# A change to a kernel

A Trainium2 kernel in Tile. Each change is traced through the code before it is run; then its result is given, and at the end why.

## The inputs

From the reference program:

~~~python
D_MODEL = 1024
BATCH = 1
SEQ = 256
DEPTH = 2
CHUNK = 64
N_META = 16
EPS = 1e-6
GLA_HEADS = 4
GLA_DV = D_MODEL // 2 // GLA_HEADS
GLA_DK = GLA_DV // 2
GLA_LOWRANK = 16
GLA_TAU = 16.0
FOX_DH = 64
FOX_HEADS = D_MODEL // 2 // FOX_DH
Q_BLOCK = 128
FORGET_BIAS_INIT = 4.0
D_FF = 128 * (-(-8 * D_MODEL // (3 * 128)))
CONV_W = 3
GLA_WIDTH = GLA_HEADS * GLA_DV
FOX_WIDTH = FOX_HEADS * FOX_DH
MIX_WIDTH = GLA_WIDTH + FOX_WIDTH
IN_SIZES = (GLA_HEADS * GLA_DK, GLA_HEADS * GLA_DK, GLA_WIDTH, GLA_WIDTH, GLA_LOWRANK,
            FOX_WIDTH, FOX_WIDTH, FOX_WIDTH, FOX_HEADS)
N_IN = sum(IN_SIZES)
DEPTH_2 = 1
ATTN_HEADS = 8
ATTN_KV_HEADS = 2
ATTN_HEAD_DIM = 64
Q_PER_KV = ATTN_HEADS // ATTN_KV_HEADS
WINDOW = 128
ATTN_BLOCK = WINDOW
ATTN_WIDTH = ATTN_HEADS * ATTN_HEAD_DIM
KV_WIDTH = ATTN_KV_HEADS * ATTN_HEAD_DIM
HGRN_HEADS = 4
HGRN_KEY_DIM = 128
HGRN_VAL_DIM = 128
HGRN_WIDTH = HGRN_HEADS * HGRN_VAL_DIM
HGRN_KEY_WIDTH = HGRN_HEADS * HGRN_KEY_DIM
def setup_inputs(seed=0):
    out = dict(first_inputs(seed))
    for name, value in second_inputs(seed + 1).items():
        if name != "x":
            out[name + "_2"] = value
    return out
def setup_inputs(seed=0):
    import zlib
    import numpy as np
    out = dict(_drawn_inputs(seed))
    spreads = {}
    factors = {'gla_norm': 2.797,
     'ln1_pre_2': 4.45,
     'ln1_post_2': 8.0,
     'ln2_post_2': 36.013,
     'attn_sinks_2': 21.648,
     'attn_out_norm_2': 5.398,
     'hgrn_lb_2': 8.0,
     'hgrn_out_norm_2': 8.0,
     'b_router_group_2': 3.673,
     'b_router_expert_2': 6.757}
    for name, (base, spread) in spreads.items():
        noise = np.random.default_rng([zlib.crc32(name.encode()), seed]).standard_normal(out[name].shape)
        drawn = base * np.exp(spread * noise) if base else spread * noise
        out[name] = __import__('jax').numpy.asarray(drawn.astype(out[name].dtype))
    for name, factor in factors.items():
        out[name] = (out[name] * factor).astype(out[name].dtype)
    return out
~~~

## The kernel

This version passes the check below. Parts that the changes do not touch are left out, as marked.

~~~python
from contextlib import ExitStack
import concourse.bass as bass
import concourse.tile as tile
from concourse import mybir
from concourse._compat import with_exitstack
F32 = mybir.dt.float32
F32R = mybir.dt.float32r
BF = mybir.dt.bfloat16
I32 = mybir.dt.int32
U32 = mybir.dt.uint32
AF = mybir.ActivationFunctionType
OP = mybir.AluOpType
AX = mybir.AxisListType
PSUM = bass.MemoryType.PSUM
# ... lines 15 to 17 left out
EPS = 1e-6
# ... lines 19 to 27 left out
def kernel_body(ctx: ExitStack, tc: tile.TileContext, a: dict, out: bass.AP, dump=None):
# ... lines 29 to 65 left out
    def x_load(c, eng):
        ks = slice(2 * c, 2 * c + 2)
        eng.dma_start(hT[:, ks], a["xT"][:, ks])
# ... lines 69 to 81 left out
    act.activation(ready, ready, AF.Copy)
    w_au = const1.tile([16, 2, 256], F32)
    W = {"q": [], "next": 0, "tiles": {}, "from": {}}
    def wsm_load(l, eng):
# ... lines 86 to 88 left out
        eng.dma_start(wsp, a["w_narrow"][l])
        W["tiles"][l, "sm"] = wsm, wsp
    def wsm_copy(l):
        wsm, wsp = W["tiles"][l, "sm"]
# ... lines 93 to 95 left out
        W["tiles"][l, "sm"] = wsm.rearrange("p k m -> p (k m)")
# ... lines 97 to 100 left out
    nhalf = const.tile([128, 16], F32)
    dve.memset(nhalf, -0.5)
# ... lines 103 to 107 left out
    def stream_add(key, ap, parts=1):
        W["q"].append((key, ap, parts))
    def stream_load(pl):
        if W["next"] == len(W["q"]):
            return
        key, ap, parts = W["q"][W["next"]]
# ... lines 114 to 119 left out
        W["tiles"][key] = v
        W["from"][key] = pl
        W["next"] += 1
    def stream_done(key):
        del W["tiles"][key]
        stream_load(W["from"].pop(key))
    P = {"seq": [], "next": 0, "out": {}, "half": [], "used": 0, "pool": 4, "cap": 1 << 30}
# ... lines 127 to 129 left out
    def piece_high(limit):
        while P["next"] < min(len(P["seq"]), limit, P["cap"]):
            i = P["next"]
            key, half = P["seq"][i]
            v = W["tiles"][key]
# ... lines 135 to 138 left out
            act.activation(wh, src, AF.Copy)
            P["half"].append((i, key, half, kk, src, wh))
            P["next"] += 1
    def piece_low():
        for i, key, half, kk, src, wh in P["half"]:
            wl = split.tile([128, 8, 128], F32R, name="wl", tag="wl", bufs=SPLITS)[:, :kk]
            eng = pool if i == 0 or i % P["pool"] == P["pool"] - 1 else dve
            eng.tensor_tensor(wl, src, wh.bitcast(F32), op=OP.subtract)
# ... lines 147 to 156 left out
    def piece_mm(po, piece, x, ks, tsl, first, last, off=0, late=False):
# ... lines 158 to 213 left out
    def expert_src(n, x):
# ... lines 215 to 217 left out
        def src():
            e = nc.values_load(W["order"][0:1, x - FIXED:x - FIXED + 1], engines=[mybir.EngineType.SP], min_val=FIXED,
# ... lines 220 to 222 left out
    for group in GROUPS:
        for some in (group[:2], group[2:]) if group is GROUPS[-1] else (group,):
# ... lines 225 to 235 left out
    def split_x(src, g, n=NT):
        xh, xl = xslot("xh"), xslot("xl")
        act.activation(xh[:, :n], src, AF.Copy, scale=g)
        dve.scalar_tensor_tensor(xl[:, :n], src, g, xh[:, :n].bitcast(F32), op0=OP.mult, op1=OP.subtract)
        return xh, xl
    def sq_acc(acc, src, first):
        if first:
            act.activation(acc, src, AF.Square)
        else:
            sq = slot("tmp", 4)[:, :acc.shape[1]]
            act.activation(sq, src, AF.Square)
            dve.tensor_tensor(acc, acc, sq, op=OP.add)
    def rms_cols(acc, n):
# ... lines 249 to 254 left out
        dve.tensor_scalar(xx[:, :m], pm, EPS, None, op0=OP.add)
        pool.tensor_tensor(r3[:, :m], xx[:, :m], nhalf[:, :m], op=OP.pow)
        return r3, offs
    def spread(r3, offs, n, pl=None):
# ... lines 259 to 262 left out
        act.activation(rbc[:, :n], pr, AF.Copy)
# ... lines 264 to 271 left out
    v = W["tiles"][key][:, 0:1024].rearrange("p (k m) -> p k m", m=128)
# ... lines 273 to 275 left out
    for k in range(8):
        xs.append(split_x(hT[:, k], col("attn_norm", k)))
        if k in (1, 4):
            hs = slice(0, 4) if k == 1 else slice(4, 8)
            act.activation(wh[:, hs], v[:, hs], AF.Copy)
# ... lines 281 to 286 left out
    def squares():
        for g in range(2):
            sq = slots.tile([128, 4, NT], F32, name="sq", tag=("fvt", "gvt")[g], bufs=1)
            act.activation(sq, hT[:, 4 * g:4 * g + 4], AF.Square)
# ... lines 291 to 294 left out
    before = const.tile([128, 128], BF)
# ... lines 296 to 325 left out
        dve.tensor_scalar(before, jp, 0.0, None, op0=OP.is_gt)
# ... lines 327 to 335 left out
    def later_setup():
# ... lines 337 to 343 left out
        act.activation(th, cols("c_2"), AF.Exp, scale=-1.0)
# ... lines 345 to 366 left out
    def ada_step(half, *at_):
# ... lines 368 to 372 left out
        for q in range(2):
            v = W["tiles"]["ada", i][:, half * 1024 + q * 512:half * 1024 + q * 512 + 512]
            to = modT[:, o:o + 1] if q else sm((128, 1), "modp", 4)
            dve.tensor_tensor_reduce(out=v, in0=v, in1=crow[q], scale=1.0, scalar=acc_, op0=OP.mult, op1=OP.add,
                                     accum_out=to)
# ... lines 378 to 406 left out
    def token_major(tag, chunks, meta, m, meta_bank=at_bank):
        vt = slots.tile([128, 2, 512], F32, name=tag, tag=tag, bufs=1)
        vm = slots.tile([m, 512], F32, name=tag + "m", tag=tag + "m", bufs=1)
        for i in range(2):
# ... lines 411 to 414 left out
            if i == 0:
                act.activation(vt[:, i], pf, AF.Copy)
# ... lines 417 to 421 left out
        act.activation(vm, p.rearrange("p a b -> p (a b)"), AF.Copy)
        return vt, vm
    for l in range(2):
# ... lines 425 to 438 left out
        def fox():
# ... lines 440 to 445 left out
            def logits(j, i):
# ... lines 447 to 457 left out
                for p in range(2):
# ... lines 459 to 461 left out
                    act.activation(e[:, :nk, p], lgs[p], AF.Exp, bias=mx, accum_out=den[i][:, h:h + 1])
            def turn(j, i):
# ... lines 464 to 467 left out
                for p in range(2):
# ... lines 469 to 473 left out
                    if p == 0:
                        act.activation(pm, pt[:32, 2], AF.Copy)
# ... lines 476 to 486 left out
            def norm(i):
# ... lines 488 to 490 left out
                act.activation(sq[:n], o.rearrange("p a b -> p (a b)"), AF.Square)
# ... lines 492 to 496 left out
                dve.tensor_scalar(f[:n, 2], f[:n, 2], EPS, None, op0=OP.add)
                pool.tensor_tensor(f[:n, 3], f[:n, 2], nhalf[:n, :8], op=OP.pow)
# ... lines 499 to 529 left out
            def meta2(e):
# ... lines 531 to 534 left out
                act.activation(pm, pt, AF.Copy)
# ... lines 536 to 568 left out
            while obs[2] is None:
                yield
            yield
            for c in range(4):
# ... lines 573 to 579 left out
                act.activation(mh, pt, AF.Copy, scale=g)
# ... lines 581 to 583 left out
        def gla_k():
# ... lines 585 to 587 left out
            for p in range(2):
# ... lines 589 to 593 left out
                act.activation(dB[p], dB[p], AF.Exp, scale=1.0 / 16)
                act.activation(dec[:, p], Bc[p][:, 79:272:64], AF.Exp, scale=1.0 / 16)
# ... lines 596 to 611 left out
            for i in range(2):
                act.activation(kd[i][:, :256], pt[:, i].rearrange("p a b -> p (a b)"), AF.Copy)
            act.activation(kdm, ptm.rearrange("p a b -> p (a b)"), AF.Copy)
# ... lines 615 to 642 left out
        def gla_o():
# ... lines 644 to 647 left out
            for par in range(2):
# ... lines 649 to 660 left out
                act.activation(sq, po.rearrange("p a b c -> p (a b c)"), AF.Square)
                act.activation(sqm, pm.rearrange("p a b -> p (a b)"), AF.Square)
# ... lines 663 to 670 left out
                dve.tensor_scalar(f[:, 0], f[:, 0], 1.0 / 128, EPS, op0=OP.mult, op1=OP.add)
                pool.tensor_tensor(f[:, 1], f[:, 0], nhalf[:, :6], op=OP.pow)
# ... lines 673 to 679 left out
        def gla_out(c):
# ... lines 681 to 688 left out
            act.activation(mh, t, AF.Copy)
# ... lines 690 to 701 left out
        def log_gates():
# ... lines 703 to 714 left out
            act.activation(ez, ez, AF.Exp, scale=-1.0)
# ... lines 716 to 739 left out
        def gr_out(t):
            th = slot("tmp", 4, name="th")
            act.activation(th, t, AF.Tanh, scale=0.5)
# ... lines 743 to 760 left out
        for n, _ in IN_TILES:
            for half in range(2):
# ... lines 763 to 789 left out
                if ts is TT and T0:
# ... lines 791 to 804 left out
        def out_1(m, po):
# ... lines 806 to 808 left out
            act.activation(xh[:, :NN], hT[:, m, T0:], AF.Copy, scale=g)
            sq = acc if m == 0 else slot("tmp", 4)
            act.activation(sq[:, :NN], hT[:, m, T0:], AF.Square)
# ... lines 812 to 819 left out
        for j, half in OUT_ORDER:
            tick()
            ks = (0, 1, 2, 3) if half else (4, 5, 6, 7)
            while any(mix[k] is None for k in ks):
# ... lines 824 to 841 left out
        def conv_1(po, c, st):
# ... lines 843 to 849 left out
            act.activation(t, hs[:, D0:NN], AF.Identity, bias=conv_bias(l, c), scale=conv_col(l, 2, c))
# ... lines 851 to 866 left out
        def conv_4(g, c, st):
# ... lines 868 to 870 left out
            act.activation(mh[:, :NO], g, AF.Copy)
# ... lines 872 to 906 left out
        def down_1(m, po):
# ... lines 908 to 915 left out
            act.activation(xh[:, :n], src, AF.Copy, scale=g)
            xs.append((xh, xl))
            sq = [acc if m == 0 else slot("tmp", 4)]
            act.activation(sq[0][:, :NO], hT[:, m, D1:], AF.Square)
            if l == 1:
                sq.append(acc2 if m == 0 else slot("tmp", 4))
                act.activation(sq[1][:, :NO], src, AF.Square, scale=col("final_norm", m))
# ... lines 923 to 940 left out
    if dump is not None and dump.shape[0] == 8:
# ... lines 942 to 954 left out
    dve.tensor_scalar(xx[:, 0:2], pm[:, 0:2], EPS, None, op0=OP.add)
    dve.scalar_tensor_tensor(xx[:, 2:4], xx[:, 0:2], EPS, pm[:, 2:4], op0=OP.mult, op1=OP.add)
    pool.tensor_tensor(rr, xx, nhalf[:, :4], op=OP.pow)
# ... lines 958 to 993 left out
    def setup2():
# ... lines 995 to 1024 left out
        for q in range(2):
# ... lines 1026 to 1028 left out
            act.activation(arow[:, 4 * q:4 * q + 4], pt, AF.Copy)
            yield
        for q in range(2):
# ... lines 1032 to 1036 left out
            for i in range(2):
                act.activation(xv[:, i, 4 * q:4 * q + 4], xt[q, i], AF.Copy, scale=rr[:, i:i + 1])
# ... lines 1039 to 1046 left out
    def gates():
# ... lines 1048 to 1067 left out
        for s_ in halves:
            act.activation(EMB[:, s_], B[:, s_], AF.Exp, scale=-1.0)
# ... lines 1070 to 1079 left out
        for i in range(2):
# ... lines 1081 to 1083 left out
            act.activation(ket[0][:, i], pt, AF.Copy, scale=par[:, 0:1])
# ... lines 1085 to 1099 left out
    def head(h):
# ... lines 1101 to 1105 left out
        act.activation(vt, pt, AF.Copy)
# ... lines 1107 to 1115 left out
        act.activation(S[:, 0], pu[0][:, 0], AF.Copy)
# ... lines 1117 to 1135 left out
    def hgrn_norm():
# ... lines 1137 to 1139 left out
        for i in range(2):
            sq = c1("sq", 2, (512,), F32)
            act.activation(sq, H["o"][i].rearrange("p a b -> p (a b)"), AF.Square)
            f = sm((128, 2, 4), "hf")
            dve.tensor_reduce(f[:, 0], sq.rearrange("p (a b) -> p a b", a=4), axis=AX.X, op=OP.add)
            dve.tensor_scalar(f[:, 0], f[:, 0], 1.0 / 128, EPS, op0=OP.mult, op1=OP.add)
            pool.tensor_tensor(f[:, 1], f[:, 0], nhalf[:, :4], op=OP.pow)
# ... lines 1147 to 1154 left out
        for h in range(4):
# ... lines 1156 to 1164 left out
            act.activation(mh[:, A2], t, AF.Copy, scale=g)
# ... lines 1166 to 1171 left out
    def swa():
# ... lines 1173 to 1179 left out
        def logits(i, j):
# ... lines 1181 to 1192 left out
            for g in range(2):
                h = 4 * g + j
                act.activation(e[:, g, :nk], lg[g], AF.Exp, bias=nm[:, g:g + 1], accum_out=den[i][:, h:h + 1])
            st[i, j] = e
        def turn(i, j):
# ... lines 1198 to 1205 left out
            if i:
                dve.tensor_copy(pT[:, 0], pt[:, 0])
                act.activation(pT[:, 1], pt[:, 1], AF.Copy)
# ... lines 1209 to 1216 left out
        def norm(i, s_):
# ... lines 1218 to 1225 left out
            elif s_ == 1:
                dve.tensor_tensor(ons[i], po[i], den[i][:, :, None].to_broadcast([128, 8, 64]), op=OP.mult)
                sq = c1("sq", 2, (512,), F32)
                act.activation(sq, ons[i].rearrange("p a b -> p (a b)"), AF.Square, accum_out=f[:, 0:1])
                dve.tensor_scalar(f[:, 1:2], f[:, 0:1], 1.0 / 512, EPS, op0=OP.mult, op1=OP.add)
                pool.tensor_tensor(f[:, 2:3], f[:, 1:2], nhalf[:, :1], op=OP.pow)
            else:
                act.activation(ons[i], ons[i], AF.Copy, scale=f[:, 2:3])
# ... lines 1234 to 1252 left out
    def swa_out(c):
# ... lines 1254 to 1261 left out
        act.activation(mh[:, A2], pt, AF.Copy, scale=g)
# ... lines 1263 to 1272 left out
    def proj_out(kind, h, po):
# ... lines 1274 to 1287 left out
        elif kind in ("h", "g"):
# ... lines 1289 to 1292 left out
            act.activation(th[:, A2], t[:, A2], AF.Tanh, scale=0.5)
# ... lines 1294 to 1313 left out
    def values(vT):
# ... lines 1315 to 1318 left out
        act.activation(H["sv"], pt, AF.Copy)
# ... lines 1320 to 1336 left out
        at(1, proj_out, kind, h, po, first=u != 1)
# ... lines 1338 to 1343 left out
    def out_mm(k, i, piece, ds=(0, 1)):
# ... lines 1345 to 1347 left out
        for x, w in ((mh, wh), (mh, wl), (ml, wh)):
            for d in ds:
                pe.matmul(pm[i][d], x[:, ti], w[:, d], start=k == 0 and x is mh and w is wh,
                          stop=k == 7 and x is ml, skip_group_check=True)
    pieces = []
    swa_out(1)
    for k in range(8):
        tick()
        while mix2[k] is None:
# ... lines 1357 to 1371 left out
    ss = sm((128, 2, 8), "ss", 1)
    pl = [bank("o%d" % i, 1, (128, 64)) for i in range(2)]
    lgt = keep.tile([128, 2, 64], F32, name="lgt")
    tt = {}
# ... lines 1376 to 1381 left out
    def mean_sq(i, d, c, src):
        sq = c1("sq", 2, (512,)).rearrange("p (a b) -> p a b", a=4)
        act.activation(sq, src, AF.Square, accum_out=ss[:, i, c + d:c + d + 1])
    def post_r(i, c, first):
        if first:
            dve.tensor_scalar(ss[:, i, c:c + 1], ss[:, i, c:c + 1], 1024 * EPS, None, op0=OP.add)
            return
        dve.tensor_scalar(ss[:, i, c + 2:c + 3], ss[:, i, c:c + 1], ss[:, i, c + 1:c + 2], 1.0 / 1024, op0=OP.add,
                          op1=OP.mult)
        pool.tensor_tensor(ss[:, i, c + 3:c + 4], ss[:, i, c + 2:c + 3], nhalf[:, :1], op=OP.pow)
    def sq_1(i, d):
        mean_sq(i, d, 0, pm[i][d].rearrange("p (a b) -> p a b", a=4))
    def gain_1(i, d):
        tt[i, d] = w2k("tt")
        dve.tensor_tensor(tt[i, d], pm[i][d], arow[:, 4 * d:4 * d + 4].rearrange("p a b -> p (a b)"), op=OP.mult)
    def sum_2(i, d):
        xd = xv[:, i, 4 * d:4 * d + 4]
        dve.scalar_tensor_tensor(xd, tt[i, d].rearrange("p (a b) -> p a b", a=4), ss[:, i, 3:4], xd, op0=OP.mult,
# ... lines 1400 to 1402 left out
    def post_3(i, d, eng):
# ... lines 1404 to 1407 left out
        if eng is act:
            act.activation(o, pt, AF.Copy)
# ... lines 1410 to 1417 left out
    def decide(i):
        ev = lgt[:, i, 8:40]
        dve.scalar_tensor_tensor(lgt[:, i], pl[i], ss[:, i, 7:8], lrow, op0=OP.mult, op1=OP.add)
# ... lines 1421 to 1443 left out
    post_r(0, 0, True), post_r(0, 0, False)
# ... lines 1445 to 1456 left out
    post_r(1, 0, True), post_r(0, 4, True), post_r(0, 4, False)
    sq_1(1, 1)
    post_r(1, 0, False)
# ... lines 1460 to 1472 left out
    post_r(1, 4, True)
    for _ in range(3):
        next(chains[0])
    post_r(1, 4, False)
# ... lines 1477 to 1481 left out
    if dump is not None and dump.shape[0] == 2:
# ... lines 1483 to 1496 left out
    def onehots(p):
# ... lines 1498 to 1500 left out
        if p == 0:
            for i in range(2):
                for s in range(n):
                    dve.tensor_scalar(PR[p][:, i, m * s:m * s + m], it[:, 1, 0:m], pos[:, i, x0 + s:x0 + s + 1],
                                      ss[:, i, 7:8], op0=OP.is_equal, op1=OP.mult)
# ... lines 1506 to 1510 left out
        for i in range(2) if p else ():
            r = ss[:, i, 7:8]
            if i:
                act.activation(PR[p][:, i], PQ[p][:, i].bitcast(F32), AF.Copy, scale=r)
# ... lines 1515 to 1517 left out
    def gather(p, q, tag="g"):
# ... lines 1519 to 1522 left out
        for c in range(4):
# ... lines 1524 to 1527 left out
            else:
                act.activation(XG[p][:, k], pg[:, c], AF.Identity, bias=bb, scale=g)
# ... lines 1530 to 1544 left out
    def gate_up(p, between):
        n_ = len(GROUPS[p])
        m = 128 // n_
        pg = b3("gu", 1)
        sg = c3("sg", 1, (256,))
        for s0 in range(0, n_, 2) if p == LAST else (0,):
            some = range(s0, s0 + 2 if p == LAST else n_)
            for c0, n in ((0, "gate"), (256, "up")):
                for k in range(8):
                    for s in some:
                        pe.matmul(pg[m * s:m * s + m, c0:c0 + 256], XG[p][:, k, m * s:m * s + m],
                                  W["tiles"][3, n, GROUPS[p][s]][:, k * 256:k * 256 + 256], start=k == 0, stop=k == 7,
                                  skip_group_check=True)
                    if (n, k) in between:
                        between[n, k]()
                for s in some:
                    stream_done((3, n, GROUPS[p][s]))
            r = slice(m * some[0], m * some[-1] + m)
            act.activation(sg[r], pg[r, 0:256], AF.Silu)
            dve.tensor_tensor(sg[r], sg[r], pg[r, 256:512], op=OP.mult)
            if p == LAST:
                last_down(s0, sg)
        return sg
    def down_1(sg):
        pt = b3("dn", 2, (2, 128))
        for f in range(2):
            pe.transpose(pt[:, f], sg[:, f * 128:(f + 1) * 128], ident)
        hm = c3("hm", 1, (2, 128))
        dve.tensor_copy(hm, pt)
        return hm
    def down_products(p, hm):
        m = 128 // len(GROUPS[p])
        def products(pd, group, c0, c1):
            pd = pd.rearrange("p (a b) -> p a b", b=256)
            for f in range(2):
                for s in group:
                    r = slice(m * s, m * s + m)
                    w = W["tiles"][3, "down", GROUPS[p][s]].rearrange("p (q f m) -> p q f m", q=4, f=2)
                    pe.matmul(pd[r], hm[:, f, r], w[:, c0 // 256:c1 // 256, f], start=f == 0, stop=f == 1,
                              skip_group_check=True)
        return products
    def down_parts(p, pd, c0, c1):
        if p not in YG:
            YG[p] = c3("yh", 1, (1024,), F32R), c3("yl", 1, (1024,), F32R)
        yh, yl = YG[p]
        act.activation(yh[:, c0:c1], pd, AF.Copy, scale=WS[p])
        dve.scalar_tensor_tensor(yl[:, c0:c1], pd, WS[p], yh[:, c0:c1].bitcast(F32), op0=OP.mult, op1=OP.subtract)
    def down_2(p, hm):
        products = down_products(p, hm)
        for d in range(2):
            pd = b3("dn", 2)
            products(pd, range(len(GROUPS[p])), d * 512, d * 512 + 512)
            down_parts(p, pd, d * 512, d * 512 + 512)
        for x in GROUPS[p]:
            stream_done((3, "down", x))
    last = {}
    def last_down(s0, sg):
        p = LAST
        if s0 == 0:
            scatter(p - 1)
            pt = b3("g", 1, (2, 128))
            for f in range(2):
                pe.transpose(pt[:, f, 0:64], sg[0:64, f * 128:(f + 1) * 128], ident[0:64, 0:64])
            hm = c3("hm", 1, (2, 128))
            dve.tensor_copy(hm[:, :, 0:64], pt[:, :, 0:64])
            pd = [b3("dn", 2) for _ in range(2)]
            last["pd"] = [pd[q // 2][:, q % 2 * 256:q % 2 * 256 + 256] for q in range(4)]
            last["products"] = down_products(p, hm)
            last["hm"] = hm
            for q in range(4):
                last["products"](last["pd"][q], range(2), q * 256, q * 256 + 256)
            return
        hm, pd = last["hm"], last["pd"]
        pt = b3("g", 1, (4, 128))
        keep_warm(14, pt[:, 3])
        for f in range(2):
            pe.transpose(pt[:, f], sg[:, f * 128:(f + 1) * 128], ident)
        dve.tensor_copy(hm[:, :, 64:128], pt[:, 0:2, 64:128])
        keep_warm(6, pt[:, 3])
        for q in range(4):
            last["products"](pd[q], (2,), q * 256, q * 256 + 256)
        for q in range(4):
            last["products"](pd[q], (3,), q * 256, q * 256 + 256)
# ... lines 1628 to 1635 stand in the diff
        for c in some:
            i, d = c // 2, c % 2
            if q is not None and d != q // 2:
                continue
            r = slice(0, 512) if q is None else slice(q % 2 * 256, q % 2 * 256 + 256)
            for n, part in enumerate(YG[p]):
                pe.matmul(y[i][d][:, r], PT[p][:, i * 128:(i + 1) * 128], part[:, d * 512 + r.start:d * 512 + r.stop],
                          start=p == 0 and n == 0, stop=p == LAST and n == 1, skip_group_check=True)
    y = [[b3("y%d%d" % (i, d), 1) for d in range(2)] for i in range(2)]
    pr = b3("gu", 1, (3, 32))
    pe.matmul(pr[:, 0], before, am[:, 0], start=True, stop=True)
    pe.matmul(pr[:, 1], onesb, am[:, 0], start=True, stop=False)
    pe.matmul(pr[:, 1], before, am[:, 1], start=False, stop=True)
    pe.matmul(pr[:, 2], onesb, am[:, 0], start=True, stop=False)
    pe.matmul(pr[:, 2], onesb, am[:, 1], start=False, stop=True)
    keep_warm(18, b3("dn", 2, (128,)))
    gx = c3("gx", 1, (2, 4))
    dve.tensor_tensor(gx, gl[:, :, 0:4], gm[:, :, 0:1].to_broadcast([128, 2, 4]), op=OP.subtract)
    wt = c3("wt", 1, (5, 2))
    dve.tensor_tensor(wt[:, 1], em[:, :, 1], em[:, :, 0], op=OP.subtract)
    pos, posA = c3("pos", 1, (2, 32)), c3("posA", 1, (2, 32))
    dve.scalar_tensor_tensor(pos, pr[:, 0:2], 1.0, am, op0=OP.add, op1=OP.mult)
    onehots(0)
    NV = 32 - FIXED
    key = c3("key", 1, (32,))[:, 0:NV]
    dve.scalar_tensor_tensor(key, pr[:, 2, FIXED:32], 32.0, it[:, 0, FIXED:32], op0=OP.mult, op1=OP.subtract)
    proc = c3("proc", 1, (32,))
    W["order"] = c3("order", 1, (NV,), I32)
    rank = c3("rank", 1, (NV,))
    def ranks(step):
        sq_ = [128, NV, NV]
        cmp = t3.tile(sq_, F32, name="cmp", tag="yh" if step else "yl", bufs=1) if step < 2 else W["cmp"]
        if step == 0:
            dve.tensor_tensor(cmp, key[:, None, :].to_broadcast(sq_), key[:, :, None].to_broadcast(sq_), op=OP.is_gt)
            dve.tensor_reduce(rank, cmp, axis=AX.X, op=OP.add)
        elif step == 1:
            dve.tensor_tensor(cmp, rank[:, None, :].to_broadcast(sq_), it[:, 0, 0:NV, None].to_broadcast(sq_),
                              op=OP.is_equal)
            dve.tensor_tensor(cmp, cmp, it[:, 0, None, FIXED:32].to_broadcast(sq_), op=OP.mult)
            W["cmp"] = cmp
        else:
            order = c3("key", 1, (32,))[:, 0:NV]
            dve.tensor_reduce(order, cmp, axis=AX.X, op=OP.add)
            dve.tensor_copy(W["order"], order)
    act.activation(gx, gx, AF.Exp)
    act.activation(wt[:, 1], wt[:, 1], AF.Exp)
    act.activation(ready, ready, AF.Silu)
    ranks(0)
    gather(0, 0)
    ranks(1)
    gather(0, 1, "dn")
    ranks(2)
    onehots(1)
    dve.tensor_reduce(wt[:, 0], gx, axis=AX.X, op=OP.add)
    dve.scalar_tensor_tensor(wt[:, 2], wt[:, 1], 1.0, wt[:, 0], op0=OP.add, op1=OP.mult)
    dve.reciprocal(wt[:, 3], wt[:, 2])
    dve.tensor_tensor(wt[:, 4], wt[:, 3], wt[:, 1], op=OP.mult)
    wf, wA = c3("wf", 1, (2, 32)), c3("wA", 1, (2, 32))
    w2 = c3("w2", 1, (2, 32, 2), F32R)
    t4 = c3("t4", 1, (2, 2, 32))
    def over_both(o, hot, v):
        for j in range(2):
            dve.tensor_tensor(t4[:, j], hot[:, j], v[:, j, :, None].to_broadcast([128, 2, 32]), op=OP.mult)
        dve.tensor_tensor(o, t4[:, 0], t4[:, 1], op=OP.add)
    def two_parts(c, w):
        dve.tensor_copy(w2[:, :, c, 0], w[:, :, c])
        dve.tensor_tensor(w2[:, :, c, 1], w[:, :, c], w2[:, :, c, 0].bitcast(F32), op=OP.subtract)
    over_both(wf, oh, wt[:, 3:5])
    two_parts(slice(0, FIXED), wf)
    def by_rank():
        dve.tensor_copy(proc[:, 0:FIXED], it[:, 0, 0:FIXED])
        dve.tensor_scalar(proc[:, FIXED:32], rank, float(FIXED), None, op0=OP.add)
        pi, pv = c3("pi", 1, (2, 2)), c3("pv", 1, (2, 2))
        for src, o in ((proc[:, None, None, :].to_broadcast([128, 2, 2, 32]), pi),
                       (pos[:, None].to_broadcast([128, 2, 2, 32]), pv)):
            dve.tensor_tensor(t4, oh, src, op=OP.mult)
            dve.tensor_reduce(o, t4, axis=AX.X, op=OP.add)
        ohA = c3("sg", 1, (2, 2, 32))
        for j in range(2):
            dve.tensor_tensor(ohA[:, j], it[:, 0:1, 0:32].to_broadcast([128, 2, 32]),
                              pi[:, j, :, None].to_broadcast([128, 2, 32]), op=OP.is_equal)
        over_both(posA, ohA, pv)
        over_both(wA, ohA, wt[:, 3:5])
        two_parts(slice(FIXED, 32), wA)
        dve.tensor_scalar(t4[:, 0, :, 0:WIDE], posA[:, :, 0:WIDE], -64.0, 0.0, op0=OP.add, op1=OP.max)
        dve.tensor_scalar(t4[:, 0, :, WIDE:32], posA[:, :, WIDE:32], -32.0, 0.0, op0=OP.add, op1=OP.max)
        mx = c3("mxo", 1, (1,))
        dve.tensor_reduce(mx, t4[:, 0], axis=AX.XY, op=OP.max)
        return mx
    over = c3("over", 1, (1,), I32)
    def most_over(mx):
        pt = b3("g", 1, (128,))
        pe.transpose(pt[0:1, :], mx, ident)
        dve.tensor_reduce(over[0:1], pt[0:1, :], axis=AX.X, op=OP.max)
    def dense():
        room = raw_tile(*R1)
        cap, wov = c3("key", 1, (32,)), c3("wA", 1, (2, 32))
        dve.tensor_scalar(cap, proc, WIDE - 0.5, 32.0, op0=OP.is_lt, op1=OP.mult)
        dve.tensor_scalar(cap, cap, 32.5, None, op0=OP.add)
        dve.tensor_tensor(wov, pos, cap[:, None].to_broadcast([128, 2, 32]), op=OP.is_gt)
        dve.tensor_tensor(wov, wov, wf, op=OP.mult)
        for i in range(2):
            h2T = t3.tile([128, 8, 128], F32, name="h2T", tag="xg%d" % (1 - LAST % 2), bufs=1)
            for k in range(8):
                z = t3.tile([128, 128], F32, name="z", tag="sg", bufs=1)
                pz = b3("g", 1, (128,))
                dve.tensor_scalar(z, xv[:, i, k], ss[:, i, 7:8], None, op0=OP.mult)
                pe.transpose(pz, z, ident)
                act.activation(h2T[:, k], pz, AF.Identity, bias=mod(3)[:, k:k + 1], scale=gains[:, 2, k:k + 1])
            with tc.For_i(0, 32, 1) as e:
                wc = c3("wc", 1, (1,))
                dve.tensor_copy(wc[:, :, None], wov[:, i:i + 1, bass.ds(e, 1)])
                pg = b3("dn", 2)
                for n, c0 in (("gate", 0), ("up", 256)):
                    sp.dma_start(room, a["w_exp_%s_2" % n][bass.ds(e, 1)].rearrange("e p m -> (e p) m"))
                    for k in range(8):
                        pe.matmul(pg[:, c0:c0 + 256], h2T[:, k], room[:, k * 256:k * 256 + 256], start=k == 0,
                                  stop=k == 7, skip_group_check=True)
                sp.dma_start(room, a["w_exp_down_2"][bass.ds(e, 1)].rearrange("e p m -> (e p) m"))
                wd = room.rearrange("p (q f m) -> p q f m", q=4, f=2)
                sg = c3("sg", 1, (256,))
                act.activation(sg, pg[:, 0:256], AF.Silu)
                dve.scalar_tensor_tensor(sg, sg, wc, pg[:, 256:512], op0=OP.mult, op1=OP.mult)
                pt = b3("g", 1, (2, 128))
                for f in range(2):
                    pe.transpose(pt[:, f], sg[:, f * 128:(f + 1) * 128], ident)
                hm = c3("hm", 1, (2, 128))
                dve.tensor_copy(hm, pt)
                for d in range(2):
                    for f in range(2):
                        pe.matmul(y[i][d].rearrange("p (a b) -> p a b", b=256), hm[:, f], wd[:, 2 * d:2 * d + 2, f],
                                  start=False, stop=False, skip_group_check=True)
    def last_sq(i, d):
        if "fin" not in W:
            W["fin"], W["res"] = [raw_tile(*R1).rearrange("p (d m) -> p d m", d=4) for _ in range(2)]
        act.activation(W["fin"][:, 2 * i + d], y[i][d], AF.Square, accum_out=ss[:, i, d:d + 1])
# ... lines 1772 to 1784 stand in the diff
        if p == LAST:
            most = nc.values_load(over[0:1, 0:1], min_val=0, max_val=256)
            with tc.If(most > 0):
                dense()
            gbrow = t3.tile([128, 8, 128], F32, name="gbrow", tag="xg%d" % (1 - p % 2), bufs=1)
            for q in range(2):
                pt = b3("g", 1, (4, 128))
                for c in range(4):
                    pe.transpose(pt[:, c], gains[:, 3, 4 * q + c:4 * q + c + 1].to_broadcast([128, 128]), ident)
                act.activation(gbrow[:, 4 * q:4 * q + 4], pt, AF.Copy)
        between = {}
        if 0 < p < LAST:
            onehots(p + 1)
            between = {("gate", 7): lambda: gather(p + 1, 0), ("up", 3): lambda: gather(p + 1, 1)}
        sg = gate_up(p, between)
        if p == LAST:
            break
        if p:
            scatter(p - 1, range(3))
        else:
            places(0), gather(1, 0, "dn")
        hm = down_1(sg)
        if p:
            scatter(p - 1, range(3, 4))
        if p == 1:
            mx = by_rank()
        if p == 0:
            gather(1, 1)
        elif p < LAST:
            places(p + 1)
        down_2(p, hm)
        if p == 0:
# ... lines 1817 to 1831 stand in the diff
        k = w.shape[0] // 128
        return w.reshape(k, 128, 2, 128).transpose(1, 2, 0, 3).reshape(128, k * 256)
    def chunks(w):
        return w.reshape(-1, 128, w.shape[1]).transpose(1, 0, 2).reshape(128, -1)
    o = {"xT": chunks(np.concatenate([v["meta_tokens"], v["x"][0]]).T).reshape(128, 8, NT)}
    w = v["w_in"]
    o["w_in"] = np.stack([np.stack([halves(w[l][:, c:c + 256]) for _, c in IN_TILES]) for l in range(2)])
    o["w_narrow"] = np.stack([chunks(np.concatenate([w[l][:, 1536:1552], w[l][:, 3088:3096]], 1)).reshape(128, 8, 24)
                              for l in range(2)])
    w = v["w_out"].reshape(2, 2, 512, 1024)[:, ::-1].reshape(2, 1024, 1024)
    o["w_out"] = np.stack([np.stack([chunks(w[l][:, j * 256:j * 256 + 256]) for j in range(4)]) for l in range(2)])
    w = v["w_up"]
    o["w_up"] = np.stack([np.stack([halves(w[l][:, j * 256:j * 256 + 256]) for j in range(22)]) for l in range(2)])
    w = v["w_down"]
    o["w_down"] = np.stack([np.stack([np.concatenate([halves(w[l][a:b, j * 256:j * 256 + 256])
                                                      for a, b in ((0, 1024), (1024, 2048), (2048, 2816))], 1)
                                      for j in range(4)]) for l in range(2)])
    w = v["w_in_2"][0]
    q = w[:, 0:512].reshape(1024, 2, 4, 64).transpose(0, 2, 1, 3).reshape(1024, 512)
    w = np.concatenate([q, w[:, 512:]], 1)
    o["w_in_2"] = np.stack([halves(w[:, j * 256:j * 256 + 256]) for j in IN2_TILES])
    o["w_out_2"] = np.stack([chunks(v["w_out_2"][0][j * 256:j * 256 + 256]) for j in range(4)])
    for n in ("gate", "up"):
        w = v["w_exp_%s_2" % n][0]
        o["w_exp_%s_2" % n] = np.ascontiguousarray(w.reshape(32, 8, 128, 256).transpose(0, 2, 1, 3)).reshape(32, 128, 2048)
    w = v["w_exp_down_2"][0]
    o["w_exp_down_2"] = np.ascontiguousarray(w.reshape(32, 2, 128, 4, 256).transpose(0, 2, 3, 1, 4)).reshape(32, 128, 2048)
    w = np.zeros((1024, 64), np.float32)
    w[:, 0:4], w[:, 8:40] = v["w_router_group_2"][0], v["w_router_expert_2"][0]
    o["w_router"] = chunks(w).reshape(128, 8, 64)
    o["w_alpha_up"] = v["w_alpha_up"]
    o["w_ada"] = v["w_ada_2"][0].T.reshape(24, 2, 128, 1024).transpose(0, 2, 1, 3).reshape(24, 128, 2048)
    bf = np.zeros((128, 2), np.float32)
    for g in (32, 64, 96):
        bf[g:g + 8] = v["b_forget"].T
    br = np.zeros((128, 64), np.float32)
    br[:, 0:4], br[:, 8:40] = v["b_router_group_2"], v["b_router_expert_2"]
    o["b_router"] = br
    special = {"b_forget": bf, "attn_sinks_2": np.broadcast_to(v["attn_sinks_2"], (128, 8))}
    for g, names in enumerate(VECTORS):
        o["vec%d" % g] = np.concatenate([special[n] if n in special else v[n].reshape(-1, 128).T for n, _ in names], 1)
    return {n: np.ascontiguousarray(w) for n, w in o.items()}
def kernel(**inputs):
    import numpy as np
    import concourse.bacc as bacc
    from concourse.bass_utils import run_bass_kernel_spmd as run
    nc = bacc.Bacc("TRN2", target_bir_lowering=False, num_devices=1)
    arrays, aps = {}, {}
    for name, v in _laid_out({n: np.asarray(v) for n, v in inputs.items()}).items():
        arrays[f"in_{name}_dram"] = v
        aps[name] = nc.dram_tensor(f"in_{name}_dram", v.shape, mybir.dt.from_np(v.dtype), kind="ExternalInput").ap()
    out = nc.dram_tensor("out_0_dram", (1, 256, 1024), F32, kind="ExternalOutput").ap()
    with tile.TileContext(nc) as tc:
        kernel_body(tc, aps, out)
    r = run(nc, [arrays], core_ids=[0])
    return r.results[0]["out_0_dram"]
~~~

## The check

Each version is built for the chip and then run in the instruction-level simulator with its race detector on. The run must end, and the outputs must be finite and agree with the reference within bounds. A version can fail by a data race, a semaphore race, a deadlock, NaN or inf, wrong values, a read of memory that it has not written, or a refusal by the build. The simulator fills memory that was never written with NaN and refuses most reads of bytes that still belong to an earlier tile. Tile gives a tile its slot at its first write; tiles of one tag take their slots in the order in which the code first writes them, while other ready work may be reordered; a deadlock over slots is found when the kernel is built.

## Change 1, to the kernel above

~~~diff
--- before.py
+++ after.py
@@ -1628,8 +1628,9 @@
             if q:
                 scatter(p, range(4), q - 1)
             down_parts(p, pd[q], q * 256, q * 256 + 256)
-            if q == 2:
-                last_sq(0, 0), last_gain(0, 0)
+            if q > 1:
+                last_sq(q - 2, 0), last_gain(q - 2, 0)
+        dve.tensor_scalar(ss[:, :, 2], ss[:, :, 0], 1.0 / 1024, EPS, op0=OP.mult, op1=OP.add)
         scatter(p, range(4), 3)
     LAST = len(GROUPS) - 1
     def scatter(p, some=range(4), q=None):
@@ -1772,13 +1773,9 @@
     def last_gain(i, d):
         tt[i, d] = W["res"][:, 2 * i + d].rearrange("p (a b) -> p a b", a=4)
         dve.tensor_tensor(tt[i, d], y[i][d].rearrange("p (a b) -> p a b", a=4), gbrow[:, 4 * d:4 * d + 4], op=OP.mult)
-    def last_sum(i, d, eng):
+    def last_sum(i, d):
         xd = xv[:, i, 4 * d:4 * d + 4]
-        if eng is pool:
-            act.activation(tt[i, d], tt[i, d], AF.Copy, scale=ss[:, i, 3:4])
-            pool.tensor_tensor(tt[i, d], tt[i, d], xd, op=OP.add)
-        else:
-            dve.scalar_tensor_tensor(tt[i, d], tt[i, d], ss[:, i, 3:4], xd, op0=OP.mult, op1=OP.add)
+        dve.scalar_tensor_tensor(tt[i, d], tt[i, d], ss[:, i, 3:4], xd, op0=OP.mult, op1=OP.add)
         o = out[0, i * 128:(i + 1) * 128, d * 512:(d + 1) * 512].rearrange("p (a b) -> p a b", a=4)
         (act if d else sp).dma_start(o, tt[i, d])
     for p in range(len(GROUPS)):
@@ -1817,15 +1814,16 @@
             places(1)
         if p == 3:
             most_over(mx)
-    for i, d in ((1, 0), (0, 1), (1, 1)):
-        last_sq(i, d)
-    last_gain(1, 0)
-    post_r(0, 0, True), post_r(1, 0, True)
+    last_sq(0, 1), last_sq(1, 1)
     last_gain(0, 1)
-    post_r(0, 0, False)
-    last_gain(1, 1)
-    post_r(1, 0, False)
-    last_sum(0, 0, dve), last_sum(0, 1, pool), last_sum(1, 0, dve), last_sum(1, 1, dve)
+    for i in range(2):
+        dve.scalar_tensor_tensor(ss[:, i, 3:4], ss[:, i, 1:2], 1.0 / 1024, ss[:, i, 2:3], op0=OP.mult, op1=OP.add)
+        pool.tensor_tensor(ss[:, i, 3:4], ss[:, i, 3:4], nhalf[:, :1], op=OP.pow)
+        if i == 0:
+            last_gain(1, 1)
+    for i in range(2):
+        for d in range(2):
+            last_sum(i, d)
 def _laid_out(v):
     import numpy as np
     def halves(w):
~~~

### Trace

1. The diff, hunk by hunk.
 - Hunk 1, tail of `last_down`: `if q == 2` becomes `if q > 1`, with calls `last_sq(q - 2, 0), last_gain(q - 2, 0)`. A new `dve.tensor_scalar` writes `ss[:, :, 2]` from `ss[:, :, 0]` before `scatter(p, range(4), 3)`. It touches PSUM tiles `y[0][0]` and `y[1][0]`, the raw tiles `W["fin"]` and `W["res"]`, and `ss`.
 - Hunk 2, `last_sum`: the `eng` argument and the Activation-plus-Pool branch go; only the DVE form remains.
 - Hunk 3, final block: two `last_sq` calls remain, `last_gain(0, 1)` and `last_gain(1, 1)` remain, and `post_r` is replaced by a `scalar_tensor_tensor` into `ss[:, i, 3:4]` and an in-place Pool power. Four `last_sum` calls follow.

2. Is `y[1][0]` complete when hunk 1 reads it at q = 3? `scatter` skips on `if q is not None and d != q // 2`, and takes `r = slice(q % 2 * 256, q % 2 * 256 + 256)`.
 - q = 0 trip: no scatter, `down_parts` for columns 0 to 255.
 - q = 1 trip: scatter with argument 0 writes columns 0 to 255 of `y[0][0]` and `y[1][0]`.
 - q = 2 trip: scatter with argument 1 writes columns 256 to 511 of both. Both d = 0 tiles have now had their final products, and `last_sq(0, 0)` follows.
 - q = 3 trip: scatter with argument 2 writes columns 0 to 255 of `y[0][1]` and `y[1][1]`, then `last_sq(1, 0)` reads `y[1][0]`.
 No later scatter names a d = 0 tile, since argument 3 gives d = 1. The sums read are whole.

3. Do the earlier reads collide with TensorE in a bank? The Trainium skill's PSUM page says that two engines on one bank and quadrant at once raise an error, reads against reads included. The four `y` tiles have separate tags, `b3("y%d%d" % (i, d), 1)`, so each has its own slot, and two live tiles never share a bank. At q = 3 TensorE writes the d = 1 tiles, while Activation squares `y[1][0]` and DVE multiplies it. Those last two share a bank; they go through tile accesses, which Tile serializes for two engines on one bank. The pair `last_sq(0, 0)`, `last_gain(0, 0)` has the same shape. No manual semaphore is removed, because none is printed there.

4. Who writes `W["fin"]`, `W["res"]` and `gbrow` before use? `if "fin" not in W` runs at the first call, still q = 2 with `last_sq(0, 0)`; then `last_gain(0, 0)` writes `W["res"]` first. First-write order is therefore the old order. `last_sq(1, 0)` writes index 2 of `fin`, and `last_gain(1, 0)` index 2 of `res`; indices 0, 2, 1, 3 are each written once. `gbrow` is made and filled in both halves under `if p == LAST`, ahead of `gate_up`, which calls `last_down`. The raw tile reuses the region kind of `room`, and `dense()` is finished before `gate_up` in program order. No new tile is created, so slots and space stay put.

5. Could the two new early operations block the last products? Activation order at q = 3: `down_parts` writes `yh[:, 768:1024]`, then the square. DVE: `yl`, then the gain, then the `tensor_scalar`. `scatter(p, range(4), 3)` needs `yh` and `yl`, which depend on `pd[3]`. The new `tensor_scalar` waits for `accum_out` of `last_sq(0, 0)` and `last_sq(1, 0)`, which wait on the scatter with argument 1, already issued. No wait points back at scatter 3. The chain has no cycle.

6. The statistic, by columns of `ss` (shape 128, 2, 8). `last_sq(i, d)` puts the sum of squares in column d. The old path was column 0 plus `1024 * EPS`, then column 2 = (column 0 + column 1) / 1024, then column 3 = column 2 to the power -0.5. The new path is column 2 = column 0 / 1024 + EPS for both i, then column 3 = column 1 / 1024 + column 2. The argument order of `scalar_tensor_tensor(out, in0, scalar, in1, op0, op1)` matches `(in0 mult scalar) add in1`, as in `sum_2`. With sums A and B both paths give (A + B) / 1024 + EPS. Column 0 for i = 1 is fresh: its writer moved to q = 3, ahead of the `tensor_scalar`. Column 1 is written by `last_sq(0, 1)` and `last_sq(1, 1)` ahead of the loop in hunk 3.

7. Does overwriting columns 2 and 3 harm another reader? `dense()`, `onehots` and `decide` use `ss[:, i, 7:8]`; `sum_2` read column 3 much earlier in the program. Column 7 is untouched, and the earlier reads precede these writes by tracked dependencies.

8. Is the in-place power sound? `pool.tensor_tensor(ss[:, i, 3:4], ss[:, i, 3:4], nhalf[:, :1], op=OP.pow)` has the same SBUF operands for input and output, one element per partition, so no later element is read after being overwritten. Each Q7 core works on its own 16 partitions, as the skill's GPSIMD page says. Its input comes from DVE, a cross-engine dependency that Tile makes wait; `last_sum` reads column 3 on DVE after the power, likewise. For i = 1 DVE writes `ss[:, 1, 3:4]`, disjoint from `ss[:, 0, 3:4]`. `nhalf` was set to -0.5 at the start.

9. Operand legality. `ss[:, :, 2]` and `ss[:, :, 0]` are both 128 by 2 with a step of 8 fp32 elements, aligned to 4 bytes, on the same partitions. Mult then add with two immediates also occurs on `f[:, 0]`. `last_gain` takes one PSUM input and one SBUF input, within the limit of one PSUM tensor input.

10. The outputs. The loop in hunk 3 runs `last_gain(1, 1)` at i = 0, so all four gains exist: (0,0), (1,0), (0,1), (1,1). `last_sum(i, d)` takes two arguments at its only printed calls. For (0, 1) the DVE form computes `tt * r + xd`, the same value as scale then add. Each result is written in place and then sent by `sp` or `act`, after a tracked write. The four DMAs cover rows 0 to 255 and both halves of 512 columns, each once.

11. Weighing. Reads, columns, operand order and coverage all close. The riskiest new access is the read of `y[1][0]` at q = 3 while TensorE still accumulates for d = 1; it is closed by `d != q // 2`, which keeps later products in other banks. The forecast is that the run ends with the same values up to rounding.

Verdict before the run: it passes the check (chance of passing: 93 in 100).

### Result

The version passed the check. It also gave the right result on a Trainium2 chip.

## Why change 1 passed

A near version was refused by the build:

~~~text
AssertionError: custom_op TENSOR_TENSOR_REDUCE: in0 and in1 are both PSUM; copy one to SBUF first
  line 1884, in kernel: kernel_body(tc, aps, out)
  line 1821, in kernel_body: last_sq(0, 1), last_sq(1, 1, dve)
  line 1775, in last_sq: dve.tensor_tensor_reduce(out=W["fin"][:, 2 * i + d], in0=y[i][d], in1=y[i][d], scale=1.0, scalar=0.0,
~~~

From that version to this one:

~~~diff
--- before.py
+++ after.py
@@ -1767,12 +1767,8 @@
                         pe.matmul(y[i][d].rearrange("p (a b) -> p a b", b=256), hm[:, f], wd[:, 2 * d:2 * d + 2, f],
                                   start=False, stop=False, skip_group_check=True)
-    def last_sq(i, d, eng=act):
+    def last_sq(i, d):
         if "fin" not in W:
             W["fin"], W["res"] = [raw_tile(*R1).rearrange("p (d m) -> p d m", d=4) for _ in range(2)]
-        if eng is act:
-            act.activation(W["fin"][:, 2 * i + d], y[i][d], AF.Square, accum_out=ss[:, i, d:d + 1])
-        else:
-            dve.tensor_tensor_reduce(out=W["fin"][:, 2 * i + d], in0=y[i][d], in1=y[i][d], scale=1.0, scalar=0.0,
-                                     op0=OP.mult, op1=OP.add, accum_out=ss[:, i, d:d + 1])
+        act.activation(W["fin"][:, 2 * i + d], y[i][d], AF.Square, accum_out=ss[:, i, d:d + 1])
     def last_gain(i, d):
         tt[i, d] = W["res"][:, 2 * i + d].rearrange("p (a b) -> p a b", a=4)
@@ -1819,8 +1815,11 @@
         if p == 3:
             most_over(mx)
-    last_sq(0, 1), last_sq(1, 1, dve)
-    dve.scalar_tensor_tensor(ss[:, :, 3], ss[:, :, 1], 1.0 / 1024, ss[:, :, 2], op0=OP.mult, op1=OP.add)
-    pool.tensor_tensor(ss[:, :, 3], ss[:, :, 3], nhalf[:, :2], op=OP.pow)
-    last_gain(0, 1), last_gain(1, 1)
+    last_sq(0, 1), last_sq(1, 1)
+    last_gain(0, 1)
+    for i in range(2):
+        dve.scalar_tensor_tensor(ss[:, i, 3:4], ss[:, i, 1:2], 1.0 / 1024, ss[:, i, 2:3], op0=OP.mult, op1=OP.add)
+        pool.tensor_tensor(ss[:, i, 3:4], ss[:, i, 3:4], nhalf[:, :1], op=OP.pow)
+        if i == 0:
+            last_gain(1, 1)
     for i in range(2):
         for d in range(2):
~~~

The place where this could most easily have broken is the square of the last PSUM sums. `y[1][1]` lies in PSUM, and a square formed as a product of two tensor inputs would name it twice. The passing version keeps every square on the Scalar engine: `act.activation(W["fin"][:, 2 * i + d], y[i][d], AF.Square, accum_out=ss[:, i, d:d + 1])` has a single tensor input.

The near version sent one square to the Vector engine with `last_sq(1, 1, dve)`, whose branch had `in0=y[i][d], in1=y[i][d]`. The build refused it: "in0 and in1 are both PSUM; copy one to SBUF first". The rule is in the message, and the Trainium skill's PSUM page agrees: a VectorE instruction may take at most one tensor input from PSUM, a second being read as zeros with no error. `last_gain` keeps to it, with `y[i][d]` in PSUM and `gbrow` as its other input.

The values hold because `scatter` skips on `d != q // 2`. After the call with argument 1, no product goes to `y[1][0]`, so the square and gain at q = 3 read a finished sum. Column 2 of `ss` becomes A / 1024 + EPS, and adding B / 1024 gives the mean that the two `post_r` calls gave.

The trace in hindsight. Steps 2, 6 and 9 decided it: finished sums in `y[1][0]`, the same mean from columns 0 and 1, and one PSUM tensor input in `last_gain`. Step 9 applied the two-input limit to the gain only; `last_sq`, whose line stands among the printed code, has one tensor input and also meets it. Steps 3 and 4 rested partly on left-out lines, since `b3` and `raw_tile` are not printed in full. The result settles both doubts for this version: the check passed and the chip gave the right result.

To carry over. When squares or products of PSUM sums are moved between the Scalar and Vector engines, check that each Vector instruction takes at most one tensor input from PSUM, the same tile named twice included.
